# RMS-norm statistics reworked: Sqrt activations removed from ScalarE, fp32r broadcast of the norm factor, direct 1/mean-square for the MLP

A Trainium2 kernel in Tile, reviewed for correctness before it was run.

## The reference

~~~python
import jax, jax.numpy as jnp
from jax import lax
import numpy as np
D_MODEL = 2048
BATCH = 1
SEQ = 256
DEPTH = 2
HEAD_DIM = 128
MIX_WIDTH = D_MODEL
N_HEADS_A = MIX_WIDTH // (2 * HEAD_DIM)
N_HEADS_B = MIX_WIDTH // (2 * HEAD_DIM)
N_HEADS_C = MIX_WIDTH // HEAD_DIM
N_KV_C = N_HEADS_C // 4
GRID_W = 64
NA_ROW_WIN = 8
NA_COL_WIN = 16
DILATED_BRANCHES = ((128, 1), (512, 4), (2048, 16))
C_RADIUS = 128
BAND_BLOCK = 128
D_FF = 4 * D_MODEL
NORM_EPS = 1e-6
NEG_INF = -1e30
kernel_name = "hybrid_natten_dilated_swa_encoder"
def rms_norm(x, g):
    xf = x.astype(jnp.float32)
    y = xf * lax.rsqrt(jnp.mean(xf * xf, axis=-1, keepdims=True) + NORM_EPS)
    return (y * g.astype(jnp.float32)).astype(x.dtype)
def split_heads(x, n_heads):
    b, t, _ = x.shape
    return x.reshape(b, t, n_heads, HEAD_DIM).transpose(0, 2, 1, 3)
def merge_heads(x):
    b, h, t, d = x.shape
    return x.transpose(0, 2, 1, 3).reshape(b, t, h * d)
def alibi_slopes(n_heads):
    return 2.0 ** (-8.0 * jnp.arange(1, n_heads + 1, dtype=jnp.float32) / n_heads)
def neighbourhood_attention(q, k, v, rpb):
    b, h, t, hd = q.shape
    rows = t // GRID_W
    kr = min(NA_ROW_WIN, rows)
    qg = q.reshape(b, h, rows, GRID_W, hd)
    kg = k.reshape(b, h, rows, GRID_W, hd)
    vg = v.reshape(b, h, rows, GRID_W, hd)
    col = jnp.arange(GRID_W)
    col_start = jnp.clip(col - NA_COL_WIN // 2, 0, GRID_W - NA_COL_WIN)
    col_idx = col_start[:, None] + jnp.arange(NA_COL_WIN)[None, :]
    dc = col_idx - col[:, None] + (NA_COL_WIN - 1)
    rpb_c = rpb.astype(jnp.float32)[:, :, dc]
    scale = HEAD_DIM ** -0.5
    def row_fn(r):
        r0 = jnp.clip(r - kr // 2, 0, rows - kr)
        q_r = lax.dynamic_index_in_dim(qg, r, axis=2, keepdims=False)
        k_w = lax.dynamic_slice_in_dim(kg, r0, kr, axis=2)[:, :, :, col_idx]
        v_w = lax.dynamic_slice_in_dim(vg, r0, kr, axis=2)[:, :, :, col_idx]
        s = jnp.einsum('bhcd,bhrckd->bhcrk', q_r, k_w).astype(jnp.float32) * scale
        dr = r0 + jnp.arange(kr) - r + (NA_ROW_WIN - 1)
        bias = jnp.take(rpb_c, dr, axis=1).transpose(0, 2, 1, 3)
        s = s + bias[None]
        p = jax.nn.softmax(s.reshape(b, h, GRID_W, kr * NA_COL_WIN), axis=-1).reshape(s.shape)
        return jnp.einsum('bhcrk,bhrckd->bhcd', p.astype(v.dtype), v_w)
    out = lax.map(row_fn, jnp.arange(rows))
    return out.transpose(1, 2, 0, 3, 4).reshape(b, h, t, hd)
def banded_attention(q, k, v, radius, dist_scale, slopes, sink=None, with_lse=False):
    n, hq, seq_len, hd = q.shape
    hkv = k.shape[1]
    grp = hq // hkv
    block = min(BAND_BLOCK, seq_len)
    n_blk = -(-seq_len // block)
    lp = n_blk * block
    span = block + 2 * radius
    qp = jnp.pad(q, ((0, 0), (0, 0), (0, lp - seq_len), (0, 0))).reshape(n, hkv, grp, lp, hd)
    pad_k = ((0, 0), (0, 0), (radius, radius + lp - seq_len), (0, 0))
    kp = jnp.pad(k, pad_k)
    vp = jnp.pad(v, pad_k)
    dist = jnp.abs(jnp.arange(block)[:, None] - jnp.arange(span)[None, :] + radius)
    band = dist <= radius
    bias = (-slopes[:, None, None] * (dist * dist_scale).astype(jnp.float32)[None]).reshape(hkv, grp, block, span)
    scale = hd ** -0.5
    if sink is not None:
        sk = sink.astype(jnp.float32).reshape(1, hkv, grp, 1)
    def block_fn(bi):
        s0 = bi * block
        qb = lax.dynamic_slice_in_dim(qp, s0, block, axis=3)
        kb = lax.dynamic_slice_in_dim(kp, s0, span, axis=2)
        vb = lax.dynamic_slice_in_dim(vp, s0, span, axis=2)
        kpos = s0 - radius + jnp.arange(span)
        valid = band & ((kpos >= 0) & (kpos < seq_len))[None, :]
        s = jnp.einsum('nkgqd,nksd->nkgqs', qb, kb).astype(jnp.float32) * scale + bias
        s = jnp.where(valid, s, NEG_INF)
        m = jnp.max(s, axis=-1)
        if sink is not None:
            m = jnp.maximum(m, sk)
        e = jnp.exp(s - m[..., None])
        den = jnp.sum(e, axis=-1)
        if sink is not None:
            den = den + jnp.exp(sk - m)
        o = jnp.einsum('nkgqs,nksd->nkgqd', (e / den[..., None]).astype(v.dtype), vb)
        if with_lse:
            return o, m + jnp.log(den)
        return o
    res = lax.map(block_fn, jnp.arange(n_blk))
    if with_lse:
        o, lse = res
        lse = lse.transpose(1, 2, 3, 0, 4).reshape(n, hq, lp)[:, :, :seq_len]
    else:
        o = res
    o = o.transpose(1, 2, 3, 0, 4, 5).reshape(n, hq, lp, hd)[:, :, :seq_len]
    if with_lse:
        return o, lse
    return o
def dilated_attention(q, k, v):
    b, h, t, hd = q.shape
    slopes = alibi_slopes(h)
    outs, lses = [], []
    for window, dil in DILATED_BRANCHES:
        sub = t // dil
        def to_res(z):
            return z.reshape(b, h, sub, dil, hd).transpose(0, 3, 1, 2, 4).reshape(b * dil, h, sub, hd)
        o, lse = banded_attention(to_res(q), to_res(k), to_res(v), window // (2 * dil), dil, slopes,
                                  with_lse=True)
        outs.append(o.reshape(b, dil, h, sub, hd).transpose(0, 2, 3, 1, 4).reshape(b, h, t, hd))
        lses.append(lse.reshape(b, dil, h, sub).transpose(0, 2, 3, 1).reshape(b, h, t))
    w = jax.nn.softmax(jnp.stack(lses, axis=0), axis=0)
    return jnp.sum(w[..., None].astype(q.dtype) * jnp.stack(outs, axis=0), axis=0)
def even_mixer(h, w_in, rpb, w_out):
    wa = N_HEADS_A * HEAD_DIM
    wb = N_HEADS_B * HEAD_DIM
    proj = h @ w_in
    qa, ka, va, qb, kb, vb = jnp.split(proj, [wa, 2 * wa, 3 * wa, 3 * wa + wb, 3 * wa + 2 * wb], axis=-1)
    oa = neighbourhood_attention(split_heads(qa, N_HEADS_A), split_heads(ka, N_HEADS_A),
                                 split_heads(va, N_HEADS_A), rpb)
    ob = dilated_attention(split_heads(qb, N_HEADS_B), split_heads(kb, N_HEADS_B),
                           split_heads(vb, N_HEADS_B))
    o = jnp.concatenate([merge_heads(oa), merge_heads(ob)], axis=-1)
    return o @ w_out
def odd_mixer(h, w_qkv, sink, w_out):
    wq = N_HEADS_C * HEAD_DIM
    wkv = N_KV_C * HEAD_DIM
    proj = h @ w_qkv
    q, k, v = jnp.split(proj, [wq, wq + wkv], axis=-1)
    o = banded_attention(split_heads(q, N_HEADS_C), split_heads(k, N_KV_C), split_heads(v, N_KV_C),
                         C_RADIUS, 1, alibi_slopes(N_HEADS_C), sink=sink)
    return merge_heads(o) @ w_out
def sq_relu_mlp(h, w1, w2):
    a = jax.nn.relu(h @ w1)
    return (a * a) @ w2
def setup_inputs(seed: int = 0) -> dict:
    key = jax.random.key(seed)
    ks = jax.random.split(key, 13)
    n_even = (DEPTH + 1) // 2
    n_odd = DEPTH // 2
    d = D_MODEL
    w_even_in = 3 * (N_HEADS_A + N_HEADS_B) * HEAD_DIM
    w_odd_in = (N_HEADS_C + 2 * N_KV_C) * HEAD_DIM
    f32 = jnp.float32
    return {
        'x': jax.random.normal(ks[0], (BATCH, SEQ, d), f32),
        'attn_norm': 1.0 + 0.02 * jax.random.normal(ks[1], (DEPTH, d), f32),
        'mlp_norm': 1.0 + 0.02 * jax.random.normal(ks[2], (DEPTH, d), f32),
        'w_mlp_in': jax.random.normal(ks[3], (DEPTH, d, D_FF), f32) * d ** -0.5,
        'w_mlp_out': jax.random.normal(ks[4], (DEPTH, D_FF, d), f32) * D_FF ** -0.5,
        'even_w_in': jax.random.normal(ks[5], (n_even, d, w_even_in), f32) * d ** -0.5,
        'even_rpb': 0.5 * jax.random.normal(ks[6], (n_even, N_HEADS_A, 2 * NA_ROW_WIN - 1, 2 * NA_COL_WIN - 1), f32),
        'even_w_out': jax.random.normal(ks[7], (n_even, MIX_WIDTH, d), f32) * MIX_WIDTH ** -0.5,
        'odd_w_qkv': jax.random.normal(ks[8], (n_odd, d, w_odd_in), f32) * d ** -0.5,
        'odd_sink': jax.random.normal(ks[9], (n_odd, N_HEADS_C), f32),
        'odd_w_out': jax.random.normal(ks[10], (n_odd, MIX_WIDTH, d), f32) * MIX_WIDTH ** -0.5,
        'final_norm': 1.0 + 0.02 * jax.random.normal(ks[11], (d,), f32),
    }
def reference(x, attn_norm, mlp_norm, w_mlp_in, w_mlp_out, even_w_in, even_rpb, even_w_out,
              odd_w_qkv, odd_sink, odd_w_out, final_norm):
    for i in range(DEPTH):
        h = rms_norm(x, attn_norm[i])
        j = i // 2
        if i % 2 == 0:
            x = x + even_mixer(h, even_w_in[j], even_rpb[j], even_w_out[j])
        else:
            x = x + odd_mixer(h, odd_w_qkv[j], odd_sink[j], odd_w_out[j])
        x = x + sq_relu_mlp(rms_norm(x, mlp_norm[i]), w_mlp_in[i], w_mlp_out[i])
    return rms_norm(x, final_norm)
_drawn_inputs = setup_inputs
def setup_inputs(seed=0):
    import zlib
    import numpy as np
    out = dict(_drawn_inputs(seed))
    spreads = {}
    factors = {'attn_norm': 5.169, 'odd_sink': 2.797, 'final_norm': 2.896}
    for name, (base, spread) in spreads.items():
        noise = np.random.default_rng([zlib.crc32(name.encode()), seed]).standard_normal(out[name].shape)
        drawn = base * np.exp(spread * noise) if base else spread * noise
        out[name] = __import__('jax').numpy.asarray(drawn.astype(out[name].dtype))
    for name, factor in factors.items():
        out[name] = (out[name] * factor).astype(out[name].dtype)
    return out
~~~

## The kernel before

This version passed the check below.

~~~python
from contextlib import ExitStack
import concourse.bass as bass
import concourse.tile as tile
from concourse import mybir
from concourse._compat import with_exitstack
F32 = mybir.dt.float32
F32R = mybir.dt.float32r
AF = mybir.ActivationFunctionType
ALU = mybir.AluOpType
AX = mybir.AxisListType
PSUM = bass.MemoryType.PSUM
P = 128
T = 256
D = 2048
KT = D // P
FF = 8192
NH = 16
NKV = 4
GRID = 64
NEG = -1e30
EPS = 1e-6
SCALE = 128.0 ** -0.5
TW = 384
HALF = KT // 2
LO_AT = 16
RAW_BUFS = 6
LATE = 12
PART_BUFS = 5
LAGS_0 = (5,4,3)
LAGS_1 = (4,5,3)
LAGS_END = (3,3,2)
def slopes(n):
    return [2.0 ** (-8.0 * (i + 1) / n) for i in range(n)]
@with_exitstack
def encoder(ctx: ExitStack, tc: tile.TileContext, a: dict, outT: bass.AP):
    nc = tc.nc
    const = ctx.enter_context(tc.tile_pool(name="const", bufs=1))
    raw = ctx.enter_context(tc.tile_pool(name="raw", bufs=RAW_BUFS))
    whi = ctx.enter_context(tc.tile_pool(name="whi", bufs=PART_BUFS))
    wlo = ctx.enter_context(tc.tile_pool(name="wlo", bufs=PART_BUFS))
    held_w = ctx.enter_context(tc.tile_pool(name="held_w", bufs=3))
    work = ctx.enter_context(tc.tile_pool(name="work", bufs=3))
    acc_ps = ctx.enter_context(tc.tile_pool(name="acc_ps", bufs=3, space=PSUM))
    aux_ps = ctx.enter_context(tc.tile_pool(name="aux_ps", bufs=1, space=PSUM))
    xs = const.tile([P, KT, T], F32, name="xs")
    u = const.tile([P, KT, 2, T], F32R, name="u")
    g = const.tile([P, 5, KT], F32, name="g")
    tabs = const.tile([P, 3, TW], F32, name="tabs")
    mask_a = const.tile([P, GRID], F32, name="mask_a")
    sink = const.tile([P, NH], F32, name="sink")
    sink_neg = const.tile([P, NH], F32, name="sink_neg")
    ident = const.tile([P, P], F32, name="ident")
    ones = const.tile([P, P], F32, name="ones")
    eps = const.tile([P, 1], F32, name="eps")
    ssq = const.tile([P, T], F32, name="ssq")
    rb = const.tile([P, T], F32, name="rb")
    rb2 = const.tile([P, T], F32, name="rb2")
    rcol = const.tile([P, 2], F32, name="rcol")
    warmed = const.tile([P, 1], F32, name="warmed")
    gate = const.tile([P, 1 + 32], F32, name="gate")
    nc.scalar.dma_start(g, a["gains"])
    nc.vector.memset(ones, 1.0)
    nc.vector.memset(eps, EPS)
    def warm(func, after):
        nc.scalar.activation(warmed, after, func)
    warm(AF.Sqrt, eps)
    def split(hi, lo, src):
        nc.scalar.activation(hi, src, AF.Copy)
        nc.vector.tensor_sub(lo, src, hi.bitcast(F32))
    AHEAD = 2
    pending = []
    loaded = []
    def need(units, held=0, flat=False):
        for i, src in enumerate(units):
            pending.extend([(src[:, :HALF, :], HALF, flat),
                            (src[:, HALF:, :], HALF - 2 if i < held else HALF, flat)])
    def part_rows(n, hi_pool=whi, lo_pool=wlo, tag=""):
        h = hi_pool.tile([P, n, P], F32R, name=tag + "h")
        l = lo_pool.tile([P, n * P + 64], F32R, name=tag + "l")
        return h, l[:, LO_AT:LO_AT + n * P].rearrange("p (k c) -> p k c", c=P)
    def load_halves(n):
        while pending and len(loaded) < n:
            src, n, flat = pending.pop(0)
            r = raw.tile([P, HALF, P], F32, name="r")
            nc.sync.dma_start(r, src)
            h, l = part_rows(HALF)
            if flat:
                h, l = (w.rearrange("p k c -> p (k c)") for w in (h, l))
                split(h, l, r.rearrange("p k c -> p (k c)"))
                loaded.append((h, l, None))
                continue
            split(h[:, :n, :], l[:, :n, :], r[:, :n, :])
            tiles = [(h[:, k, :], l[:, k, :]) for k in range(n)]
            if n < HALF:
                h, l = part_rows(2, held_w, held_w, "h")
                split(h, l, r[:, n:, :])
                tiles += [(h[:, k, :], l[:, k, :]) for k in range(2)]
            loaded.append((h, l, tiles))
    def take_half():
        load_halves(AHEAD + 1)
        return loaded.pop(0)
    def take_unit():
        return take_half()[2] + take_half()[2]
    now = [0]
    tasks = []
    def later(steps, fn):
        tasks.append((now[0] + steps, len(tasks), fn))
        tasks.sort(key=lambda t: t[0])
    def run_due():
        while tasks and tasks[0][0] <= now[0]:
            tasks.pop(0)[2]()
    def tick():
        now[0] += 1
        run_due()
    def finish_tasks():
        while tasks:
            now[0] = max(now[0], tasks[0][0])
            run_due()
    def k_range(ps, parts, act, ks, first=True, last=True, summed=False):
        for k in ks:
            h, l = parts[k]
            start, stop = first and k == 0, last and k == KT - 1
            if summed:
                nc.tensor.matmul(ps[:, :T], h, act[:, k, 0, :], start=start, stop=False)
                nc.tensor.matmul(ps[:, :T], h, act[:, k, 1, :], start=False, stop=False)
            else:
                nc.tensor.matmul(ps, h, act[:, k].rearrange("p a t -> p (a t)"),
                                 start=start, stop=False)
            nc.tensor.matmul(ps[:, :T], l, act[:, k, 0, :], start=False, stop=stop)
            if k % 4 == 3:
                tick()
    def score_bank():
        return aux_ps.tile([P, 2, T], F32, name="s_ps", bufs=2).rearrange("p a t -> p (a t)")
    def unit(done, act, srcs=1, summed=False, ps=None):
        if ps is None:
            ps = acc_ps.tile([P, 2 * T], F32, name="acc")
        for i in range(srcs):
            k_range(ps, take_unit(), act[:, i * KT:(i + 1) * KT], range(KT), i == 0, i == srcs - 1, summed)
        done(ps)
    def some_units(done, act):
        ps = [acc_ps.tile([P, 2 * T], F32, name="acc") for _ in done]
        parts = []
        for i in range(len(done)):
            parts.append(take_unit())
            if act is not u:
                assert heads_done >= set(range(KT - 2))
            k_range(ps[i], parts[i], act, range(KT - 2))
        if act is not u:
            finish_tasks()
        for i in range(len(done)):
            k_range(ps[i], parts[i], act, range(KT - 2, KT))
            done[i](ps[i])
    def joined(ps):
        t = work.tile([P, T], F32, name="t", bufs=2)
        nc.scalar.activation(t, ps[:, T:], AF.Copy)
        z = work.tile([P, T], F32, name="z", bufs=4)
        nc.vector.tensor_add(z, ps[:, :T], t)
        return z
    def gained(k, which, x=None):
        gk = g[:, which, k:k + 1]
        if x is None:
            x = xs[:, k, :]
        if which == 4:
            nc.scalar.activation(x, x, AF.Copy, scale=gk)
        else:
            nc.scalar.activation(u[:, k, 0, :], x, AF.Copy, scale=gk)
            nc.vector.scalar_tensor_tensor(u[:, k, 1, :], x, gk, u[:, k, 0, :].bitcast(F32),
                                           op0=ALU.mult, op1=ALU.subtract)
    def squares(k, x=None):
        if x is None:
            x = xs[:, k, :]
        if k == 0:
            nc.scalar.activation(ssq, x, AF.Square)
        else:
            sq = work.tile([P, T], F32, name="sq", bufs=2)
            nc.scalar.activation(sq, x, AF.Square)
            nc.vector.tensor_add(ssq, ssq, sq)
    norm = {"ready": False, "waiting": []}
    def finish_norm(last=None, to=None):
        ps = aux_ps.tile([P, 512], F32, name="m_ps", bufs=2)
        parts = [ssq] if last is None else [ssq, last]
        for j in range(2):
            for n, part in enumerate(parts):
                nc.tensor.matmul(ps[:, j:j + 1], part[:, j * P:(j + 1) * P], ones[:, 0:1],
                                 start=n == 0, stop=n == len(parts) - 1)
        r0, v, e = (work.tile([P, 2], F32, name=n, bufs=1) for n in ("r0", "v", "e"))
        nc.scalar.activation(r0, ps[:, :2], AF.Sqrt, bias=eps, scale=1.0 / D)
        nc.vector.tensor_scalar(v, ps[:, :2], 1.0 / D, EPS, op0=ALU.mult, op1=ALU.add)
        nc.vector.reciprocal(r0, r0)
        nc.vector.scalar_tensor_tensor(e, r0, -0.5, r0, op0=ALU.mult, op1=ALU.mult)
        nc.vector.tensor_mul(e, e, v)
        nc.vector.scalar_tensor_tensor(rcol, e, 1.5, r0, op0=ALU.add, op1=ALU.mult)
        diag = work.tile([P, 2, P], F32, name="diag", bufs=1)
        for j in range(2):
            nc.vector.tensor_scalar(diag[:, j, :], ident, rcol[:, j:j + 1], None, op0=ALU.mult)
        def along():
            out = aux_ps.tile([P, 512], F32, name="m_ps", bufs=2)
            nc.tensor.matmul(out[:, :T], ones, diag.rearrange("p j t -> p (j t)"), start=True, stop=True)
            to(out[:, :T])
        return along
    def norm_for_heads():
        def to(r):
            nc.vector.tensor_copy(rb, r)
            norm["ready"] = True
            while norm["waiting"]:
                norm["waiting"].pop(0)()
        later(2, finish_norm(to=to))
        warm(AF.Exp, rcol[:, 0:1])
    def norm_for_mlp():
        def to(r):
            nc.scalar.activation(rb2, r, AF.Square)
        later(2, finish_norm(to=to))
        norm["ready"] = False
    def head_parts(pool, name, bufs, scale, keep):
        def done(ps):
            z = joined(ps)
            def rest():
                nc.vector.scalar_tensor_tensor(z, z, scale, rb, op0=ALU.mult, op1=ALU.mult)
                w = pool.tile([P, 2, T], F32R, name=name, bufs=bufs)
                split(w[:, 0, :], w[:, 1, :], z)
                keep.append(w)
            if norm["ready"]:
                rest()
            else:
                norm["waiting"].append(rest)
        return done
    def value_products(ps, k, h, l):
        for j in range(2):
            js = slice(j * P, (j + 1) * P)
            out = ps[:, j * T:(j + 1) * T].rearrange("p (a c) -> p a c", a=2)
            for n, (x, y) in enumerate(((0, h), (0, l), (1, h))):
                nc.tensor.matmul(out, u[:, k, x, js], y, start=k == 0 and j == 0 and n == 0,
                                 stop=k == KT - 1 and n == 2, skip_group_check=True)
    def value_pair(pool, keep):
        ps = acc_ps.tile([P, 2 * T], F32, name="acc")
        for half in range(2):
            parts = [take_half()[:2] for _ in range(2)]
            for kk in range(HALF):
                h, l = (w[:, (kk % 4) * T:(kk % 4 + 1) * T].rearrange("p (a c) -> p a c", a=2)
                        for w in parts[kk // 4])
                value_products(ps, half * HALF + kk, h, l)
                if kk % 2 == 1:
                    tick()
        keep_values(pool, keep, ps)
    def keep_values(pool, keep, ps):
        assert norm["ready"]
        ps = ps.rearrange("p (a t) -> p a t", a=2)
        w = pool.tile([P, 2, 2, T], F32R, name="v", bufs=1)
        for j in range(2):
            nc.scalar.activation(w[:, 0, j, :], ps[:, j, :], AF.Copy, scale=rcol[:, j:j + 1])
            nc.vector.scalar_tensor_tensor(w[:, 1, j, :], ps[:, j, :], rcol[:, j:j + 1],
                                           w[:, 0, j, :].bitcast(F32), op0=ALU.mult, op1=ALU.subtract)
        keep.append(w)
    def attend(pool, o, head, q, k, v, side, biases, lags, sunk=False):
        def scores():
            if not q or not k:
                later(1, scores)
                return
            qh, kh, bias = q[0], k[0], biases()
            s_ps = aux_ps.tile([P, 2, T], F32, name="s_ps", bufs=2)
            for i in range(2):
                qs = slice(i * P, (i + 1) * P)
                for n, (x, y) in enumerate(((0, 0), (0, 1), (1, 0))):
                    nc.tensor.matmul(s_ps[:, i, :], qh[:, x, qs], kh[:, y, :], start=n == 0, stop=n == 2)
            s = pool.tile([P, 2, T], F32, name="s", bufs=2)
            st = pool.tile([P, 8], F32, name="st", bufs=4)
            rd = pool.tile([P, 2], F32, name="rd", bufs=4)
            for i in range(2):
                nc.vector.tensor_tensor_reduce(s[:, i, :], s_ps[:, i, :], bias[i], -1.0, 3e38,
                                               ALU.add, ALU.min, st[:, i:i + 1])
            nm, den = st[:, 0:2], st[:, 2:4]
            if sunk:
                nc.vector.tensor_scalar(nm, nm, sink_neg[:, head:head + 1], None, op0=ALU.min)
            for i in range(2):
                nc.scalar.activation(s[:, i, :], s[:, i, :], AF.Exp, bias=st[:, i:i + 1], scale=-1.0,
                                     accum_out=st[:, 2 + i:3 + i])
            if sunk:
                nc.scalar.activation(st[:, 6:8], nm, AF.Exp, bias=sink[:, head:head + 1])
                nc.vector.tensor_add(den, den, st[:, 6:8])
            nc.vector.reciprocal(rd, den)
            for i in range(2):
                nc.vector.tensor_scalar(s[:, i, :], s[:, i, :], rd[:, i:i + 1], None, op0=ALU.mult)
            later(lags[1], lambda: weights(s))
        def weights(s):
            p_ps = aux_ps.tile([P, 2, T], F32, name="p_ps", bufs=1)
            for j in range(2):
                for i in range(2):
                    nc.tensor.transpose(p_ps[:, j, i * P:(i + 1) * P], s[:, i, j * P:(j + 1) * P], ident)
            pt = pool.tile([P, 2, 2, T], F32R, name="pt", bufs=2)
            split(pt[:, 0], pt[:, 1], p_ps)
            state["pt"] = pt
            state["at"] = now[0]
            try_values()
        def try_values():
            if not v or now[0] < state["at"] + lags[2]:
                later(1, try_values)
            else:
                values()
        def values():
            pt, vv = state["pt"], v[0]
            o_ps = aux_ps.tile([P, 512], F32, name="m_ps", bufs=2)
            n = 0
            for j in range(2):
                for x, y in ((0, 0), (0, 1), (1, 0)):
                    nc.tensor.matmul(o_ps[:, :T], vv[:, x, j, side * P:(side + 1) * P], pt[:, y, j, :],
                                     start=n == 0, stop=n == 5)
                    n += 1
            split(o[:, head, 0, :], o[:, head, 1, :], o_ps[:, :T])
            heads_done.add(head)
        state = {}
        later(lags[0], scores)
    heads_done = set()
    def project_out(o, which):
        def done(c):
            def fn(ps):
                z = joined(ps)
                nc.vector.tensor_add(xs[:, c, :], xs[:, c, :], z)
                gained(c, which)
                squares(c)
            return fn
        some_units([done(c) for c in range(3)], o)
        heads_done.clear()
        for c in range(3, KT):
            unit(done(c), o, ps=score_bank() if c == 3 else None)
            if c == 8:
                warm(AF.Sqrt, ssq[:, 0:1])
    def toeplitz(pool, slope, which):
        def fn():
            t = pool.tile([P, TW], F32, name="toep", bufs=2)
            made = nc.vector.scalar_tensor_tensor(t, tabs[:, 0, :], -slope, tabs[:, which, :],
                                                  op0=ALU.mult, op1=ALU.add)
            if which == 1:
                tc.keep_in_program_order(made)
            return [t[:, P - P * i:P - P * i + T] for i in range(2)]
        return fn
    def mlp(layer, which_next):
        with tc.tile_pool(name=f"mlp{layer}", bufs=1) as pool:
            for b in range(2):
                hid = pool.tile([P, 2 * KT, 2, T], F32R, name="hid")
                def hidden(j):
                    def fn(ps):
                        z = joined(ps)
                        nc.vector.scalar_tensor_tensor(z, z, 0.0, z, op0=ALU.max, op1=ALU.mult)
                        split(hid[:, j, 0, :], hid[:, j, 1, :], z)
                    return fn
                def added(c, final):
                    def fn(ps):
                        if final:
                            last_added(ps)
                            return
                        z = joined(ps)
                        y = work.tile([P, T], F32, name="y", bufs=1)
                        nc.vector.tensor_mul(y, z, rb2)
                        nc.vector.tensor_add(xs[:, c, :], xs[:, c, :], y)
                        if b == 1:
                            if which_next == 4:
                                squares(c)
                                gained(c, which_next)
                            else:
                                gained(c, which_next)
                                squares(c)
                    return fn
                if b == 0:
                    some_units([hidden(0), hidden(1)], u)
                    later(2, norm_for_mlp)
                for j in range(2 if b == 0 else 0, 2 * KT):
                    unit(hidden(j), u)
                for c in range(KT):
                    final = which_next == 4 and b == 1 and c == KT - 1
                    unit(added(c, final), hid, srcs=2, summed=final)
    w0, w1 = a["even_w_in"], a["odd_w_qkv"]
    for p in range(1, 8):
        base = 2 * p if p < 4 else 24 + 2 * (p - 4)
        for i in range(2):
            need([w0[base + i], w0[base + 8 + i]])
        need([a["even_w_v"][p, i] for i in range(2)], flat=True)
    need([a["even_w_out"][c] for c in range(KT)], 3)
    def mlp_units(layer):
        for b in range(2):
            need([a["w_mlp_in"][layer, b * 2 * KT + j] for j in range(2 * KT)],
                 2 if b == 0 else 0)
            need([a["w_mlp_out"][layer, b, c, i] for c in range(KT) for i in range(2)])
    mlp_units(0)
    for p in range(2):
        need([w1[NH + 2 * p + i] for i in range(2)], 2 if p == 0 else 0)
        need([a["odd_w_v"][p, i] for i in range(2)], flat=True)
        need([w1[8 * p + i] for i in range(8)])
    need([a["odd_w_out"][c] for c in range(KT)], 3)
    mlp_units(1)
    wps = aux_ps.tile([P, 512], F32, name="m_ps", bufs=2)
    for _ in range(10):
        nc.tensor.matmul(wps[:, :P], ones, ones, start=True, stop=True)
    packs = []
    for k in range(KT):
        r = raw.tile([P, HALF, P], F32, name="r")
        nc.sync.dma_start(r, a["start"][k])
        packs.append(r)
    sps = [acc_ps.tile([P, 2 * T], F32, name="acc") for _ in range(2)]
    sps += [score_bank() for _ in range(2)]
    vps = aux_ps.tile([P, 2, T], F32, name="p_ps", bufs=1).rearrange("p a t -> p (a t)")
    for k in range(KT):
        r = packs[k]
        x = r[:, :2, :].rearrange("p a c -> p (a c)")
        gained(k, 0, x)
        h, l = (w[:, :6, :] for w in part_rows(HALF))
        split(h, l, r[:, 2:, :])
        squares(k, x)
        if k == LATE:
            opened = nc.gpsimd.tensor_copy(gate[:, 0:1], r[:, 0, 0:1]).ins
        for i in range(4):
            nc.tensor.matmul(sps[i], h[:, i, :], u[:, k].rearrange("p a t -> p (a t)"), start=k == 0, stop=False)
            nc.tensor.matmul(sps[i][:, :T], l[:, i, :], u[:, k, 0, :], start=False, stop=k == KT - 1)
        value_products(vps, k, h[:, 4:, :], l[:, 4:, :])
    with tc.issue_after(opened):
        nc.gpsimd.dma_start(ident, a["ident"])
        nc.gpsimd.dma_start(mask_a, a["mask_a"])
    later(1, norm_for_heads)
    with tc.tile_pool(name="attn0", bufs=1) as pool:
        o = pool.tile([P, NH, 2, T], F32R, name="o")
        sl = slopes(8)
        def grid_bias(h):
            def fn():
                rel = rels[h]
                return [rel[:, 2 - 2 * i:6 - 2 * i, :].rearrange("p j c -> p (j c)") for i in range(2)]
            return fn
        rels = []
        def make_grid_bias(h):
            rel = pool.tile([P, 6, GRID], F32, name="rel", bufs=4)
            nc.gpsimd.dma_start(rel, a["rpb"][h])
            nc.gpsimd.tensor_tensor(rel, rel, mask_a[:, None, :].to_broadcast([P, 6, GRID]), op=ALU.add)
            rels.append(rel)
        with tc.issue_after(opened):
            for h in range(2):
                make_grid_bias(h)
            nc.gpsimd.dma_start(tabs, a["tabs"])
            nc.gpsimd.dma_start(sink, a["sink"].partition_broadcast(P))
            nc.gpsimd.tensor_scalar(sink_neg, sink, -1.0, None, op0=ALU.mult)
        def bias_of(h):
            return grid_bias(h) if h < 8 else toeplitz(pool, sl[h - 8], 1)
        q, k, v = [[], []], [[], []], []
        load_halves(1)
        for i in range(2):
            for j, (dst, name, sc) in enumerate(((q, "q", SCALE), (k, "k", 1.0))):
                head_parts(pool, name, 2, sc, dst[i])(sps[2 * i + j])
            load_halves(2)
            attend(pool, o, i, q[i], k[i], v, i, bias_of(i), (LAGS_0[0] + 4 * i,) + LAGS_0[1:])
        norm["waiting"].append(lambda v=v: keep_values(pool, v, vps))
        for p in range(1, 8):
            for h in range(2 * p, 2 * p + 2):
                if h < 8:
                    make_grid_bias(h)
            if p < 5:
                ks = slice(4 * p - 4, 4 * p)
                nc.sync.dma_start(xs[:, ks, :], a["xT"][:, ks, :])
            q, k, v = [[], []], [[], []], []
            for i in range(2):
                for j, (dst, name, sc) in enumerate(((q, "q", SCALE), (k, "k", 1.0))):
                    unit(head_parts(pool, name, 2, sc, dst[i]), u)
                h = 2 * p + i
                attend(pool, o, h, q[i], k[i], v, i, bias_of(h), LAGS_0)
            value_pair(pool, v)
        project_out(o, 1)
        finish_tasks()
    mlp(0, 2)
    with tc.tile_pool(name="attn1", bufs=1) as pool:
        o = pool.tile([P, NH, 2, T], F32R, name="o")
        sl = slopes(16)
        for p in range(2):
            k, v = [[], []], []
            done = [head_parts(pool, "k", 2, 1.0, k[i]) for i in range(2)]
            if p == 0:
                some_units(done, u)
                later(2, norm_for_heads)
            else:
                for i in range(2):
                    unit(done[i], u)
            value_pair(pool, v)
            for i in range(8):
                h = 8 * p + i
                q = []
                unit(head_parts(pool, "q", 2, SCALE, q), u)
                attend(pool, o, h, q, k[i // 4], v, i // 4, toeplitz(pool, sl[h], 2),
                       LAGS_1 if h < NH - 3 else LAGS_END, True)
        project_out(o, 3)
        finish_tasks()
    last_sq = work.tile([P, T + 56], F32, name="last_sq", bufs=1)[:, :T]
    def last_added(ps):
        y = work.tile([P, T], F32, name="y", bufs=1)
        for j in range(2):
            js = slice(j * P, (j + 1) * P)
            nc.vector.tensor_mul(y[:, js], ps[:, js], rb2[:, js])
            nc.vector.tensor_add(xs[:, KT - 1, js], xs[:, KT - 1, js], y[:, js])
            nc.scalar.activation(last_sq[:, js], xs[:, KT - 1, js], AF.Square)
        gained(KT - 1, 4)
    mlp(1, 4)
    def to(r):
        for k0, k1 in ((0, 1), (1, 2)) + tuple((k, k + 2) for k in range(2, KT, 2)):
            ks = slice(k0, k1)
            nc.vector.tensor_mul(xs[:, ks, :], xs[:, ks, :], r[:, None, :].to_broadcast([P, k1 - k0, T]))
            nc.sync.dma_start(outT[:, ks, :], xs[:, ks, :])
    finish_norm(last_sq, to)()
def _tables(np):
    d = np.abs(np.arange(P)[:, None] - np.arange(TW)[None, :] + P)
    count = (d <= 64).astype(np.int64) + (d % 4 == 0) + (d % 16 == 0)
    tabs = np.zeros((P, 3, TW), np.float32)
    tabs[:, 0] = d
    tabs[:, 1] = np.where(count > 0, np.log(np.maximum(count, 1)), NEG)
    tabs[:, 2] = np.where(d <= 128, 0.0, NEG)
    c = np.arange(P) % GRID
    start = np.clip(c - 8, 0, GRID - 16)
    col = np.arange(GRID)[None, :]
    inside = (col >= start[:, None]) & (col < start[:, None] + 16)
    return tabs, np.where(inside, 0.0, NEG).astype(np.float32)
def _grid_biases(np, rpb):
    r, c, j, i = np.ix_(range(2), range(GRID), range(6), range(GRID))
    rows, cols = np.broadcast_arrays(5 - r + j, 15 - c + i)
    at = rows * 31 + cols
    return rpb.reshape(rpb.shape[0], -1)[:, np.clip(at, 0, 464)].reshape(-1, P, 6, GRID)
def _units(np, w):
    k, n = w.shape
    return np.ascontiguousarray(w.reshape(k // P, P, n // P, P).transpose(2, 1, 0, 3))
def _value_units(np, w):
    k, n = w.shape
    return np.ascontiguousarray(
        w.reshape(2, KT // 2, P, n // T, T).transpose(3, 0, 2, 1, 4).reshape(n // T, 2, P, KT, P))
def kernel(**inputs):
    import numpy as np
    import concourse.bacc as bacc
    from concourse.bass_utils import run_bass_kernel_spmd
    x = {k: np.asarray(v) for k, v in inputs.items()}
    tabs, mask_a = _tables(np)
    gains = np.concatenate([np.stack([x["attn_norm"][i], x["mlp_norm"][i]]) for i in range(2)]
                           + [x["final_norm"][None]])
    w_in = x["even_w_in"][0].reshape(KT, P, -1)
    xT = np.ascontiguousarray(x["x"][0].T).reshape(KT, P, T)
    host = {
        "start": np.concatenate([xT] + [w_in[:, :, c:c + n] for c, n in
                                        ((0, P), (1024, P), (P, P), (1024 + P, P), (2048, T))],
                                axis=2).reshape(KT, P, HALF, P),
        "xT": xT.transpose(1, 0, 2),
        "gains": gains.reshape(5, KT, P).transpose(2, 0, 1),
        "tabs": tabs,
        "mask_a": mask_a,
        "ident": np.eye(P, dtype=np.float32),
        "rpb": _grid_biases(np, x["even_rpb"][0]),
        "sink": x["odd_sink"][0],
        "even_w_in": _units(np, x["even_w_in"][0]),
        "even_w_v": np.concatenate([_value_units(np, x["even_w_in"][0][:, c:c + 1024]) for c in (2048, 5120)]),
        "odd_w_v": _value_units(np, x["odd_w_qkv"][0][:, 2560:]),
        "even_w_out": _units(np, x["even_w_out"][0]),
        "odd_w_qkv": _units(np, x["odd_w_qkv"][0]),
        "odd_w_out": _units(np, x["odd_w_out"][0]),
        "w_mlp_in": np.stack([_units(np, x["w_mlp_in"][i]) for i in range(2)]),
        "w_mlp_out": np.ascontiguousarray(
            x["w_mlp_out"].reshape(2, 2, 2, KT, P, KT, P).transpose(0, 1, 5, 2, 4, 3, 6)),
    }
    nc = bacc.Bacc("TRN2", target_bir_lowering=False, num_devices=1)
    arrays, args = {}, {}
    for name, v in host.items():
        v = np.ascontiguousarray(v)
        arrays[f"in_{name}"] = v
        args[name] = nc.dram_tensor(f"in_{name}", v.shape, mybir.dt.from_np(v.dtype), kind="ExternalInput").ap()
    outT = nc.dram_tensor("outT", (P, KT, T), F32, kind="ExternalOutput").ap()
    with tile.TileContext(nc) as tc:
        encoder(tc, args, outT)
    r = run_bass_kernel_spmd(nc, [arrays], core_ids=[0])
    got = r.results[0]["outT"]
    return np.ascontiguousarray(got.transpose(1, 0, 2).reshape(1, D, T).transpose(0, 2, 1))
~~~

## The change

The change takes the Sqrt activation out of the kernel so that ScalarE can stay on the Exp table set and never pay a table switch around a norm. The per-token factor is now computed on VectorE from the mean square, with the existing Newton refinement kept. Where `last is None`, its broadcast along the free axis runs as two fp32r matmuls over a high and a low part. The MLP norm needs only the inverse mean square, so it sums `ssq` with an all-ones fp32r matmul and takes a reciprocal directly. The two column sums now share one PSUM accumulation start.

~~~diff
--- before.py
+++ after.py
@@ -50,8 +50,9 @@
     sink = const.tile([P, NH], F32, name="sink")
     sink_neg = const.tile([P, NH], F32, name="sink_neg")
     ident = const.tile([P, P], F32, name="ident")
     ones = const.tile([P, P], F32, name="ones")
+    ones_r = const.tile([P, P], F32R, name="ones_r")
     eps = const.tile([P, 1], F32, name="eps")
     ssq = const.tile([P, T], F32, name="ssq")
     rb = const.tile([P, T], F32, name="rb")
     rb2 = const.tile([P, T], F32, name="rb2")
@@ -62,9 +63,10 @@
     nc.vector.memset(ones, 1.0)
     nc.vector.memset(eps, EPS)
     def warm(func, after):
         nc.scalar.activation(warmed, after, func)
-    warm(AF.Sqrt, eps)
+    warm(AF.Exp, eps)
+    nc.vector.tensor_copy(ones_r, ones)
     def split(hi, lo, src):
         nc.scalar.activation(hi, src, AF.Copy)
         nc.vector.tensor_sub(lo, src, hi.bitcast(F32))
     AHEAD = 2
@@ -178,25 +180,36 @@
     norm = {"ready": False, "waiting": []}
     def finish_norm(last=None, to=None):
         ps = aux_ps.tile([P, 512], F32, name="m_ps", bufs=2)
         parts = [ssq] if last is None else [ssq, last]
-        for j in range(2):
-            for n, part in enumerate(parts):
+        for n, part in enumerate(parts):
+            for j in range(2):
                 nc.tensor.matmul(ps[:, j:j + 1], part[:, j * P:(j + 1) * P], ones[:, 0:1],
-                                 start=n == 0, stop=n == len(parts) - 1)
+                                 start=n == 0 and j == 0, stop=n == len(parts) - 1, skip_group_check=True)
         r0, v, e = (work.tile([P, 2], F32, name=n, bufs=1) for n in ("r0", "v", "e"))
-        nc.scalar.activation(r0, ps[:, :2], AF.Sqrt, bias=eps, scale=1.0 / D)
         nc.vector.tensor_scalar(v, ps[:, :2], 1.0 / D, EPS, op0=ALU.mult, op1=ALU.add)
-        nc.vector.reciprocal(r0, r0)
+        nc.vector.tensor_scalar(r0, v, -0.5, None, op0=ALU.mult)
         nc.vector.scalar_tensor_tensor(e, r0, -0.5, r0, op0=ALU.mult, op1=ALU.mult)
         nc.vector.tensor_mul(e, e, v)
         nc.vector.scalar_tensor_tensor(rcol, e, 1.5, r0, op0=ALU.add, op1=ALU.mult)
-        diag = work.tile([P, 2, P], F32, name="diag", bufs=1)
-        for j in range(2):
-            nc.vector.tensor_scalar(diag[:, j, :], ident, rcol[:, j:j + 1], None, op0=ALU.mult)
+        if last is None:
+            hi = work.tile([P, 2], F32R, name="v", bufs=1)
+            lo = work.tile([P, 2], F32R, name="e", bufs=1)
+            nc.vector.tensor_copy(hi, rcol)
+            nc.vector.tensor_sub(lo, rcol, hi.bitcast(F32))
+            parts = [x.bitcast(F32) for x in (hi, lo)]
+            diag = work.tile([P, 2, 2, P], F32R, name="diag", bufs=1)
+        else:
+            parts = [rcol]
+            diag = work.tile([P, 1, 2, P], F32, name="diag", bufs=1)
+        for n, part in enumerate(parts):
+            for j in range(2):
+                nc.vector.tensor_scalar(diag[:, n, j, :], ident, part[:, j:j + 1], None, op0=ALU.mult)
         def along():
             out = aux_ps.tile([P, 512], F32, name="m_ps", bufs=2)
-            nc.tensor.matmul(out[:, :T], ones, diag.rearrange("p j t -> p (j t)"), start=True, stop=True)
+            for n in range(len(parts)):
+                nc.tensor.matmul(out[:, :T], ones_r if last is None else ones,
+                                 diag[:, n].rearrange("p j t -> p (j t)"), start=n == 0, stop=n == len(parts) - 1)
             to(out[:, :T])
         return along
     def norm_for_heads():
         def to(r):
@@ -204,13 +217,19 @@
             norm["ready"] = True
             while norm["waiting"]:
                 norm["waiting"].pop(0)()
         later(2, finish_norm(to=to))
-        warm(AF.Exp, rcol[:, 0:1])
     def norm_for_mlp():
-        def to(r):
-            nc.scalar.activation(rb2, r, AF.Square)
-        later(2, finish_norm(to=to))
+        hi = work.tile([P, T], F32R, name="t", bufs=2)
+        lo = work.tile([P, T], F32R, name="sq", bufs=2)
+        split(hi, lo, ssq)
+        def along():
+            ps = aux_ps.tile([P, 512], F32, name="m_ps", bufs=2)
+            nc.tensor.matmul(ps[:, :T], ones_r, hi, start=True, stop=False)
+            nc.tensor.matmul(ps[:, :T], ones_r, lo, start=False, stop=True)
+            nc.vector.tensor_scalar(rb2, ps[:, :T], 1.0 / D, EPS, op0=ALU.mult, op1=ALU.add)
+            nc.vector.reciprocal(rb2, rb2)
+        later(2, along)
         norm["ready"] = False
     def head_parts(pool, name, bufs, scale, keep):
         def done(ps):
             z = joined(ps)
@@ -321,10 +340,8 @@
         some_units([done(c) for c in range(3)], o)
         heads_done.clear()
         for c in range(3, KT):
             unit(done(c), o, ps=score_bank() if c == 3 else None)
-            if c == 8:
-                warm(AF.Sqrt, ssq[:, 0:1])
     def toeplitz(pool, slope, which):
         def fn():
             t = pool.tile([P, TW], F32, name="toep", bufs=2)
             made = nc.vector.scalar_tensor_tensor(t, tabs[:, 0, :], -slope, tabs[:, which, :],
~~~

## The check

The check is the build for the chip, then a run in the instruction-level simulator with its race detector on. The run must end, and the outputs must be finite and agree with the reference within bounds. The ways it can end:

A. it passes
B. a data race: two accesses to the same memory (SBUF, PSUM or DRAM) that nothing orders, a PSUM bank conflict among them
C. a semaphore race: a wait that different increments can meet, or an increment or clear that is not ordered with a wait and can change what the wait sees
D. deadlock or hang: instructions wait on each other for ever, whether the build finds the cycle, the simulator stops, or the run times out
E. NaN or inf turns up in an output or on the way
F. wrong values: finite, but they differ from the reference by more than the check allows
G. a read of memory that was never written or still holds another tile's data, or an access out of bounds
H. the build refuses the kernel: no space, an operand or instruction that the hardware rules do not allow, or a check of the builder such as low-precision accumulation
I. the chip stops the program with an error

## The review, before the run

**Least trusted: the seed in `finish_norm`.**
- The old code set `r0 = 1/sqrt(v)` with a Sqrt activation and a reciprocal. One Newton step followed: `e = -0.5*r0*r0*v`, `rcol = (e+1.5)*r0`.
- The new seed is `nc.vector.tensor_scalar(r0, v, -0.5, None, op0=ALU.mult)`, which is `-0.5*v`, not `v` to the power -0.5.
- The step therefore gives `rcol = -0.5*v*(1.5 - v^3/8)`. At v = 1 that is -0.6875 instead of 1. One Newton step cannot repair it, and it diverges as v grows.

**Does it stay finite?**
- Layer 0: v ≈ 1, rcol ≈ -0.69. With gains near 5.17, q, k and v have std ≈ 3.55. Scores have std ≈ 12.6, so softmax is nearly one-hot, and attention adds variance ≈ 10. `norm_for_mlp` is independent and correct, and the MLP adds about 1.5. The mean square entering layer 1 is about 12.
- Layer 1: v ≈ 12 gives rcol ≈ 0.5·12·(216-1.5) ≈ 1300. Values have std ≈ 1300·3.5·5.17 ≈ 2.3e4. The factor grows like v^4, so one-hot attention favours the larger tokens. Scores near 1e9 are safe, because the row maximum is subtracted and den ≥ 1. The residual mean square becomes about 5e8 to 2e9.
- MLP 1: `hid` is about 1e9 and `rb2` about 1e-9, so its result is finite.
- Final norm: rcol ≈ v^4/16 ≈ 4e33 to 1e36. The output is `xs` times gain (about 7e4 to 1.3e5) times rcol. That is about 3e38 at the low end before the larger elements, and 1e41 at the high end. fp32 ends at 3.4e38, so inf is expected in `outT`.
- If some token passes v ≈ 8.6e9, rcol itself becomes inf. By fp32 arithmetic alone, `ident` times inf would then put NaN in `diag`, which the matmul would spread to every token of that half.
- If the estimate is too high, the outputs are finite and wildly wrong.

**PSUM accumulation in `finish_norm`.** `start=n == 0 and j == 0` clears the bank's bits once. Column 1 then finds its bit clear and overwrites, and the n = 1 pass adds to both columns. The Trainium skill's PSUM page describes this idiom. Safe.

**Tag reuse.**
- `hi` takes the slot of `v` and `lo` takes that of `e`. The last reads of `v` and `e` (`tensor_mul(e, e, v)` and the `rcol` op) precede the new first writes. Safe.
- In `norm_for_mlp`, `hi` and `lo` borrow one of two `t` and `sq` slots. `along` runs two ticks later, before the next `joined`. No cycle.
- `diag` with one buffer is read two ticks later, before the next `finish_norm`. Safe.

**Closure.** `parts` is rebound before `along` runs, giving two parts with `ones_r` and fp32r `diag`, or `[rcol]` with fp32 `ones`. Operand dtypes match in both cases.

**fp32r producers.** `ones_r`, `hi`, `lo` and `diag` are each written by a VectorE or ScalarE op with an fp32r output, as existing tiles are. Safe.

**SBUF.** Const is about 59.3 KB, raw 24.6, whi 20.5, wlo 21.8, held 6.9, work 12.6 and attn0 66.8. The total is about 212,480 bytes against about 212,992 usable. It fits, narrowly. MLP needs about 211,200.

**PSUM banks.** acc 3, s_ps 2, m_ps 2 and p_ps 1 make 8, unchanged.

**MLP norm.** `rb2 = 1/(ssq/D + eps)` equals the old squared factor. `ssq` is not rewritten until after it is read. Correct.

**Order.** `ident` is still loaded before `diag` needs it. Tile supplies all semaphores, and no manual ordering changed.

**Tables.** Exp is warmed once and no Sqrt use remains.

Chances: A 2%, B 1%, C 1%, D 1%, E 67%, F 22%, G 1%, H 4%, I 1%.

Forecast: E

## The result

The version produced NaN or inf.

~~~text
NonfiniteError: xs_79 has 32750 nonfinite elements, 99.945068359375%
~~~

## The repair

A later version passed the same check. Against the failing version:

~~~diff
--- before.py
+++ after.py
@@ -64,7 +64,7 @@
     nc.vector.memset(eps, EPS)
     def warm(func, after):
         nc.scalar.activation(warmed, after, func)
-    warm(AF.Exp, eps)
+    warm(AF.Sqrt, eps)
     nc.vector.tensor_copy(ones_r, ones)
     def split(hi, lo, src):
         nc.scalar.activation(hi, src, AF.Copy)
@@ -186,8 +186,9 @@
                 nc.tensor.matmul(ps[:, j:j + 1], part[:, j * P:(j + 1) * P], ones[:, 0:1],
                                  start=n == 0 and j == 0, stop=n == len(parts) - 1, skip_group_check=True)
         r0, v, e = (work.tile([P, 2], F32, name=n, bufs=1) for n in ("r0", "v", "e"))
+        nc.scalar.activation(r0, ps[:, :2], AF.Sqrt, bias=eps, scale=1.0 / D)
         nc.vector.tensor_scalar(v, ps[:, :2], 1.0 / D, EPS, op0=ALU.mult, op1=ALU.add)
-        nc.vector.tensor_scalar(r0, v, -0.5, None, op0=ALU.mult)
+        nc.vector.reciprocal(r0, r0)
         nc.vector.scalar_tensor_tensor(e, r0, -0.5, r0, op0=ALU.mult, op1=ALU.mult)
         nc.vector.tensor_mul(e, e, v)
         nc.vector.scalar_tensor_tensor(rcol, e, 1.5, r0, op0=ALU.add, op1=ALU.mult)
@@ -218,6 +219,7 @@
             while norm["waiting"]:
                 norm["waiting"].pop(0)()
         later(2, finish_norm(to=to))
+        warm(AF.Exp, rcol[:, 0:1])
     def norm_for_mlp():
         hi = work.tile([P, T], F32R, name="t", bufs=2)
         lo = work.tile([P, T], F32R, name="sq", bufs=2)
@@ -341,6 +343,8 @@
         heads_done.clear()
         for c in range(3, KT):
             unit(done(c), o, ps=score_bank() if c == 3 else None)
+            if c == 8:
+                warm(AF.Sqrt, ssq[:, 0:1])
     def toeplitz(pool, slope, which):
         def fn():
             t = pool.tile([P, TW], F32, name="toep", bufs=2)
~~~

## Which parts matter

Each of these was run through the same check:

- only the part of the repair at lines 67 to 67 (from `warm(AF.Exp, eps)`) of the failing version: produced NaN or inf, as before
- only the part of the repair at lines 189 to 190 (from `nc.vector.tensor_scalar(v, ps[:, :2], 1.0 / D, EPS, op0=ALU.mult, op1=`) of the failing version: passed the check
- only the part of the repair at lines 221 to 221 (from `def norm_for_mlp():`) of the failing version: produced NaN or inf ("NonfiniteError: dt.float32@rcol_93_set:[[2, 128], [1, 1]]_acted has 128 nonfinite elements, 100%")
- only the part of the repair at lines 344 to 344 (from `def toeplitz(pool, slope, which):`) of the failing version: produced NaN or inf, as before

## Why

The fault is the seed of the Newton step in `finish_norm`. The line `nc.vector.tensor_scalar(r0, v, -0.5, None, op0=ALU.mult)` stores `-0.5*v`. The step needs an approximation of one over the square root of `v`, which the Sqrt activation and `reciprocal` supplied before.

The three unchanged lines then compute:
- `e = -0.5*r0*r0 = -v^2/8`
- `e*v = -v^3/8`
- `rcol = (1.5 - v^3/8)*(-0.5*v) = v^4/16 - 0.75*v`

At v = 1 this gives -0.6875 instead of 1. At v = 12 it gives about 1287 instead of 0.29. The step is meant to refine a seed for which `r0*r0*v` is near 1 and the sign is right. Here that product is `v^3/4`.

The error compounds. Layer 0 starts near v = 1, so its factor is wrong but moderate. The residual it leaves has a larger mean square, and the norm before the layer 1 heads turns that into a large factor. The run of only line 221 supports this. There `warm(AF.Exp, rcol[:, 0:1])` is back while the bad seed remains, and the message names `rcol_93` with `_acted` and 128 nonfinite elements, 100%. An Exp that overflows in fp32 needs an input above about 88.7, which means v above about 6.2. A large negative factor would have given zero. So every token of the first half had a large positive `rcol` there.

In the failing version that warm is absent, so the run goes on. The attention of layer 1 adds values scaled by that factor to `xs`. The final norm then raises the new mean square to the fourth power.

The message names `xs_79` with 32750 nonfinite elements, 99.945%, so the access holds 32768 elements. That is 128 × 256, the size of the first product in the last `to`, `nc.vector.tensor_mul(xs[:, ks, :], xs[:, ks, :], r...)` with `ks` of one block. The message names `xs_79` and not `rcol`, which speaks against an infinite `rcol`. The 18 finite elements are not a multiple of 128. They fit a product in which only elements very near zero stay below 3.4e38.

The repair at lines 189 to 190 removes the cause. It restores `nc.scalar.activation(r0, ps[:, :2], AF.Sqrt, bias=eps, scale=1.0 / D)` and `nc.vector.reciprocal(r0, r0)`, so `r0*r0*v` is close to 1 again. That part alone passed, comparison with the reference included, so it is a cure.

The three `warm` lines have nothing to do with the fault. Each was run alone and each run still gave NaN or inf. They place table switches early, which bears on time. The passing run of lines 189 to 190 lacks them all.

The rest of the change stays in the passing version: `ones_r`, the fp32r `diag` in two parts, the shared PSUM start and the new `norm_for_mlp`. It is cleared by that, as far as this check goes.

The evidence does not settle which access to `xs` was reported, nor which write made its values nonfinite; the one-block adds to `xs` and the Copy in `gained` have the same element count, and the final product is inferred from that count together with the estimated magnitudes. The exact magnitudes are estimates. The two lines of the decisive part were not run separately.

## On a chip

The chip would do harm too: the seed and the Newton step are plain fp32 VectorE operations, so it would compute the same wrong norm factor and write overflowed or badly wrong outputs. This rests on the code's arithmetic and on the Trainium skill's "VectorE: DVE Perf Modes", which states that VectorE computes in fp32; no chip run is shown.

## The review in hindsight

The review named the cause and the letter. The deciding step was reading the operator of the new line: "The new seed is ... which is `-0.5*v`, not `v` to the power -0.5." It then put the seed through the three following lines and got -0.6875 at v = 1.

It also had to choose between wrong values and overflow. It did so by following the mean square through both layers, with a layer 1 factor of about 1300 and a final product of 3e38 to 1e41. The Exp overflow on `rcol` in the run of line 221 agrees with a large positive factor at that place. The 18 finite elements agree with a product beyond the fp32 range at the end.

One small imprecision: it expected the inf "in `outT`". The final product is written in place to `xs` before the DMA, so `xs` is where a check meets it first.

## What to carry to other kernels

When a change replaces the seed of an iterative refinement, put easy numbers through the seed and the step, at least one of them other than 1, because v = 1 cannot tell one power of v from another; here v = 1 must give 1 and gives -0.6875, and v = 4 must give 0.5 and gives 13. A Newton step repairs a small error in its seed; it cannot be relied on to repair a seed of the wrong form or sign. To tell wrong values from overflow, follow the magnitude through every later use: a norm factor that grows with its input instead of shrinking can compound from layer to layer.
